# A change to a kernel

A Trainium2 kernel in raw Bass for eight cores. Each change is traced through the code before it is run; then its result is given, and at the end why.

## The inputs

From the reference program:

~~~python
D_MODEL = 1024
BATCH = 16
SEQ = 2048
DEPTH = 2
DEC_BATCH = 32
DEC_SEQ = 64
PAST_LEN = 4096
CHUNK = 64
GMLP_CHUNK = 128
GMLP_GROUPS = 4
GMLP_WIDTH = D_MODEL
GMLP_GROUP_DIM = GMLP_WIDTH // GMLP_GROUPS
HGRN_EXPAND = 128
HGRN_HEADS = D_MODEL // HGRN_EXPAND
HGRN_DK = HGRN_EXPAND
HGRN_DV = D_MODEL // HGRN_HEADS
HGRN_QK_WIDTH = HGRN_HEADS * HGRN_DK
HGRN_WIDTH = HGRN_HEADS * HGRN_DV
HGRN_BLOCK = 16
N_BRANCH = 2
IN_SIZES = (GMLP_WIDTH, GMLP_WIDTH, GMLP_WIDTH, HGRN_QK_WIDTH, HGRN_QK_WIDTH, HGRN_WIDTH, HGRN_WIDTH, D_MODEL, D_MODEL)
IN_COLS = sum(IN_SIZES)
EPS = 1e-6
kernel_name = "gmlp_hgrn2_gated_streaming_step"
def setup_inputs(seed: int = 0) -> dict:
    key = jax.random.key(seed)
    ks = jax.random.split(key, 24)
    nrm = jax.random.normal
    D = D_MODEL
    return {
        "x_prompt": nrm(ks[0], (BATCH, SEQ, D), jnp.float32),
        "x_sample": nrm(ks[1], (DEC_BATCH, DEC_SEQ, D), jnp.float32),
        "state_hgrn": 0.5 * nrm(ks[2], (DEPTH, DEC_BATCH, HGRN_HEADS, HGRN_DK, HGRN_DV), jnp.float32),
        "c_prompt": nrm(ks[3], (BATCH, D), jnp.float32),
        "c_sample": nrm(ks[4], (DEC_BATCH, D), jnp.float32),
        "w_ada": 0.5 * D ** -0.5 * nrm(ks[5], (DEPTH, D, 3 * D), jnp.float32),
        "b_ada": 0.01 * nrm(ks[6], (DEPTH, 3 * D), jnp.float32),
        "norm_g": 1.0 + 0.05 * nrm(ks[7], (DEPTH, D), jnp.float32),
        "w_in": D ** -0.5 * nrm(ks[8], (DEPTH, D, IN_COLS), jnp.float32),
        "ln_v_g": 1.0 + 0.05 * nrm(ks[9], (DEPTH, GMLP_WIDTH), jnp.float32),
        "ln_v_b": 0.01 * nrm(ks[10], (DEPTH, GMLP_WIDTH), jnp.float32),
        "w_s": 0.5 * GMLP_CHUNK ** -0.5 * nrm(ks[11], (DEPTH, GMLP_GROUPS, GMLP_CHUNK, GMLP_CHUNK), jnp.float32),
        "b_s": 1.0 + 0.1 * nrm(ks[12], (DEPTH, GMLP_GROUPS, GMLP_CHUNK), jnp.float32),
        "lb_raw": nrm(ks[13], (DEPTH, HGRN_QK_WIDTH), jnp.float32),
        "gnorm_g": 1.0 + 0.05 * nrm(ks[14], (DEPTH, HGRN_WIDTH), jnp.float32),
        "w_pa": GMLP_WIDTH ** -0.5 * nrm(ks[15], (DEPTH, GMLP_WIDTH, D), jnp.float32),
        "w_pb": HGRN_WIDTH ** -0.5 * nrm(ks[16], (DEPTH, HGRN_WIDTH, D), jnp.float32),
        "w_o": D ** -0.5 * nrm(ks[17], (DEPTH, D, D), jnp.float32),
        "final_g": 1.0 + 0.05 * nrm(ks[18], (D,), jnp.float32),
    }
~~~

## The kernel

This version passes the check below. Parts that the changes do not touch are left out, as marked.

~~~python
import numpy as np
import ml_dtypes
from contextlib import ExitStack
import concourse.bass as bass
import concourse.mybir as mybir
from concourse.bass_utils import run_bass_kernel_spmd
F32 = mybir.dt.float32
BF16 = mybir.dt.bfloat16
U32 = mybir.dt.uint32
AF = mybir.ActivationFunctionType
ALU = mybir.AluOpType
EPS = 1e-6
D = 1024
NT = 9
NPT = 8
NW = 3
NBLK = 30
B_Q, B_ZB, B_F, B_I, B_V, B_U, B_ZA, B_MRG, B_O, B_ADA = 0, 2, 4, 6, 8, 10, 12, 14, 22, 24
class Tick:
    def __init__(self, sem, p, s=None, first=2 * NPT, step=1):
        self.sem, self.p, self.s, self.first, self.step = sem, p, p if s is None else s, first, step
    def at(self, rnd, k):
        return self.step * (min(rnd, self.first) * self.p + max(0, rnd - self.first) * self.s + k)
# ... lines 24 to 28 left out
UNITS = unit_list()
UNIT_OF = {tl: u for u, tl in enumerate(UNITS)}
NU = len(UNITS)
def shape_of(t):
    if t < NPT:
        return dict(p=True, T=512, NB=4, seq=t // 4, first=t % 4 == 0, last=t % 4 == 3, segs=[(0, 512, t // 4)])
    return dict(p=False, T=256, NB=2, seq=None, first=True, last=True, segs=[(i * 64, i * 64 + 64, 2 + i) for i in range(4)])
def weight_order():
    out = []
# ... lines 38 to 50 stand in the diff
    dram_out = lambda name, shape, dt=F32: nc.dram_tensor(name, list(shape), dt, kind="ExternalOutput").ap()
    xp_d = dram_in("xp", [NPT, 128, 8, 512])
    xs_d = dram_in("xs", [128, 8, 256])
    cT = dram_in("cT", [128, 8, 6])
    s0 = dram_in("s0", [2, 4, 128, 8, 128])
    wall = dram_in("wall", [2, NBLK, 128, 8 * 512])
# ... lines 57 to 64 stand in the diff
    yp_d = dram_out("yp", [NPT, 128, 8, 512])
    ys_d = dram_out("ys", [128, 8, 256])
# ... lines 67 to 69 left out
    wsc = nc.dram_tensor("wsc", [2, NBLK, 128, 8 * 512], BF16).ap()
    bspd = nc.dram_tensor("bspd", [4, 128, D], F32).ap()
    with ExitStack() as es:
        def sb(name, shape, dt=F32):
            return es.enter_context(nc.sbuf_tensor("sb_" + name, list(shape), dt))
        def sem(name):
            return es.enter_context(nc.semaphore(name))
        xT = [sb(f"x{i}", [128, 8, 512]) for i in range(2)]
        hT = [sb(f"h{i}", [128, 8, 512], BF16) for i in range(2)]
        wb = [sb(f"wb{i}", [128, 8, 512], BF16) for i in range(NW)]
        S = sb("S", [128, 2, 8, 128]); Zb = sb("Zb", [128, 2, 8, 128], BF16)
        vtok = sb("vtok", [128, 4, 1024], BF16); itok = sb("itok", [128, 4, 1024], BF16)
        kdT = sb("kdT", [128, 4, 1024], BF16); szb = sb("szb", [128, 4, 1024], BF16)
        gu = sb("gu", [128, 8, 512], BF16); ktl = sb("ktl", [128, 8, 512], BF16)
        qx = sb("qx", [128, 8, 4, 192], BF16); kd = sb("kd", [128, 4, 512], BF16)
        fr = sb("fr", [128, 8, 512])
        ATs = sb("ATs", [128, 2, 4, 128], BF16); sq = sb("sq", [128, 2, 512])
        xn = sb("xn", [128, 2, 512]); xa = sb("xa", [128, 3, 512]); rT = sb("rT", [128, 512])
        WTs = sb("WTs", [128, 4, 512], BF16); Bsp = sb("Bsp", [128, 8, 128])
# ... lines 89 to 91 left out
        pv = sb("pv", [128, 2, 64]); fg = sb("fg", [128, 8]); mod = sb("mod", [128, 2, 24, 6])
        cTs = sb("cTs", [128, 8, 6]); scb = sb("scb", [128, 8, 6], BF16)
        lbv = sb("lbv", [128, 8]); lnoml = sb("lnoml", [128, 8]); bk = sb("bk", [128, 2, 8])
        st6 = sb("st6", [128, 4, 2, 2, 3]); mv = sb("mv", [128, 4, 2]); rsv = sb("rsv", [128, 4])
        ss = sb("ss", [128, 8, 4]); rg = sb("rg", [128, 8, 4]); mhalf = sb("mhalf", [128, 4])
        pbank = [es.enter_context(nc.psum_tensor(f"pb{i}", [128, 512], F32)) for i in range(8)]
# ... lines 98 to 103 stand in the diff
        bcb = itok[:, 2:4, :].rearrange("p a b -> p (a b)").bitcast(F32)
# ... lines 105 to 121 left out
        full = sem("psum_full")
        t_q = tick("silu_q", 16, 8); t_zb = tick("silu_zb", 8, 4); t_e = tick("exp_f", 8); t_L = tick("ln_f", 8)
# ... lines 124 to 132 left out
        t_fy = tick("x_final", 8, first=NT); t_mod = tick("mod", 0); t_dc = tick("dve_const", 0); t_su = tick("setup", 0)
        t_lf = tick("log_f", 8, first=NPT); t_arg = tick("k_arg", 8); t_df = tick("frame_diffs", 4); t_kd = tick("kd", 8, 16)
# ... lines 135 to 154 stand in the diff
            held = set()
            freed = [None] * 8
            st = dict(clock=0, full=0, w=-1)
            def bank(tag, tick_, value, hold=False):
                i = min((j for j in range(8) if j not in held), key=lambda j: stamp[j])
                st["clock"] += 1
                stamp[i] = st["clock"]
                if hold:
                    held.add(i)
                if freed[i] is not None:
                    e.wait_ge(freed[i][0].sem, freed[i][1])
                freed[i] = (tick_, value)
                where[tag] = i
                return pbank[i]
            def unhold(tag):
                held.discard(where[tag])
                st["clock"] += 1
                stamp[where[tag]] = st["clock"]
            def closes(tag, ins):
                st["full"] += 1
                nfull[tag] = st["full"]
                ins.then_inc(full, 1)
# ... lines 177 to 183 stand in the diff
            def mod_mm(pm, col, src):
                for j in range(4):
                    for kc in range(8):
                        ins = e.matmul(pm[:, col + j * 6:col + j * 6 + 6], lhsT=src[:, kc, j * 128:(j + 1) * 128], rhs=scb[:, kc, :], start=kc == 0, stop=kc == 7)
                return ins
# ... lines 189 to 202 left out
            for u, (t, l) in enumerate(UNITS):
                q = shape_of(t)
                T, NB = q["T"], q["NB"]
# ... lines 206 to 209 left out
                def fm_group(tag, w_, j, src, tick_, value, hold=False, chunks=False):
                    p_ = bank(tag, tick_, value, hold)
                    for kc in range(8):
                        if chunks:
                            e.wait_ge(t_h.sem, t_h.at(u, (kc + 1) * ns))
                        ins = e.matmul(p_[:, :T], lhsT=w_[:, kc, j * 128:(j + 1) * 128], rhs=src[:, kc, :T], start=kc == 0, stop=kc == 7)
                    closes(tag, ins)
                def tok_group(tag, w_, tb, tick_, value):
                    p_ = bank(tag, tick_, value)
# ... lines 219 to 235 stand in the diff
                        w, w_ = weights()
# ... lines 237 to 261 stand in the diff
                for h in range(8):
                    if h % 4 == 0:
                        w, w_ = weights()
# ... lines 265 to 271 stand in the diff
                        k = half * NB + tb
# ... lines 273 to 278 stand in the diff
                    for tb in range(4):
                        ins = e.transpose(pt[:, tb * 128:(tb + 1) * 128], kd[:, h % 4, tb * 128:(tb + 1) * 128], identb[:])
                    closes(("kt", u, h), ins)
# ... lines 282 to 314 left out
                def outputs(k):
# ... lines 316 to 319 left out
                    for i in range(4):
# ... lines 321 to 323 left out
                        if q["p"]:
                            ins = e.matmul(o_, lhsT=qx[:, h, b, 0:128], rhs=Zb[:, b % 2, h, :], start=False, stop=True)
                        else:
                            e.matmul(po[0:64, i * 128:(i + 1) * 128], lhsT=qx[:, h, b, 0:64], rhs=Zb[:, 0, h, :], start=False, stop=True)
                            ins = e.matmul(po[64:128, i * 128:(i + 1) * 128], lhsT=qx[:, h, b, 64:128], rhs=Zb[:, 1, h, :], start=False, stop=True, tile_position=(0, 64))
                    closes(("o", u, k), ins)
                def yT(h):
                    pt = bank(("yT", u, h), t_yT, t_yT.at(u, h + 1))[:, :].bitcast(BF16)
                    e.wait_ge(t_yb.sem, t_yb.at(u, 4 * (2 * (NB - 1) + h // 4) + 4))
# ... lines 333 to 340 stand in the diff
                        if d == 0:
# ... lines 342 to 346 left out
                    else:
# ... lines 348 to 352 left out
                        else:
# ... lines 354 to 356 left out
                            p_ = bank(("sp", u, fc), t_s, t_s.at(u, fc + 1))
                            for tb in range(NB):
                                ins = e.matmul(p_[:, tb * 128:(tb + 1) * 128], lhsT=vtok[:, tb, fc * 128:(fc + 1) * 128],
                                               rhs=WTs[:, 2 * var + l, (fc // 2) * 128:(fc // 2 + 1) * 128], start=True, stop=True)
# ... lines 361 to 366 stand in the diff
                    if d >= 4 and d % 2 == 0 and (d - 4) // 2 <= NS:
# ... lines 368 to 397 left out
                for dcc in range(8):
                    if dcc % 4 == 0:
                        w, w_ = weights()
# ... lines 401 to 405 left out
                if u + 1 < NU and UNITS[u + 1][0] == t:
# ... lines 407 to 413 stand in the diff
            def rstd(tag, tk, rnd, T):
                e.activation(out=rT[:, :T], in_=pbank[where[tag]][:, :T], func=AF.Ln, scale=1.0, bias=EPS)._wait_ge(full, nfull[tag]).then_inc(tk.sem, 1)
# ... lines 416 to 438 left out
            for u, (t, l) in enumerate(UNITS):
                q = shape_of(t)
                T, NB = q["T"], q["NB"]
# ... lines 442 to 449 left out
                for k in range(2 * NB):
                    half, tb = k // NB, k % NB
                    e.activation(out=szb[:, tb, half * 512:(half + 1) * 512], in_=pbank[where[("zb", u, k)]][:, :], func=AF.Silu)._wait_ge(full, nfull[("zb", u, k)]).then_inc(t_zb.sem, 1)
                if u and UNITS[u - 1][1] == 1:
# ... lines 454 to 460 stand in the diff
                        e.wait_ge(t_rel.sem, t_rel.at(u, s - 1))
                        e.activation(out=ktl[:, s - 2, :T], in_=W(r)[:, :T], func=AF.Exp, scale=1.0, bias=lnoml[:, s - 2:s - 1] if l else 0.0)._wait_ge(t_arg.sem, t_arg.at(u, s - 1)).then_inc(t_ek.sem, 1)
# ... lines 463 to 497 left out
                for d in range(ND):
                    if d < 2 * NB:
                        tb, half = d // 2, d % 2
                        if tb >= 2:
                            e.wait_ge(t_vn.sem, t_vn.at(u, tb - 1))
                        elif not q["p"] and l == 1:
                            e.wait_ge(d_vo, 32)
# ... lines 505 to 510 stand in the diff
                        if fc >= 2:
                            e.wait_ge(t_ya.sem, t_ya.at(u, fc - 1))
                        e.activation(out=E(fc % 2)[:, :T], in_=pbank[where[("za", u, fc)]][:, :T], func=AF.Silu)._wait_ge(full, nfull[("za", u, fc)]).then_inc(t_z.sem, 1)
# ... lines 514 to 523 left out
                for dc in range(8):
                    for j in range(2):
# ... lines 526 to 528 left out
                        elif dc == 0 and j == 0:
                            e.wait_ge(t_vn.sem, t_vn.at(u, NB if q["p"] else 4))
# ... lines 531 to 537 stand in the diff
                elif u + 1 < NU:
                    norm_rstd(u + 1)
                    for c in range(8):
                        h_chunk(u + 1, c)
# ... lines 542 to 555 stand in the diff
                e.tensor_tensor(out=mod[:, l, n0:n1, :], in0=pbank[where[tag]][:, 0:n * 6].rearrange("p (a b) -> p a b", b=6),
                                in1=pv[:, l, n0:n1].unsqueeze(2).to_broadcast([128, n, 6]), op=ALU.add).then_inc(t_mod.sem, 1)
            def mod_scale(l, seen):
                e.scalar_tensor_tensor(out=mod[:, l, 8:16, :], in0=mod[:, l, 8:16, :], scalar=1.0,
# ... lines 560 to 565 stand in the diff
                e.wait_ge(t_rn.sem, t_rn.at(u, 2))
# ... lines 567 to 571 left out
            def final(t):
                T = shape_of(t)["T"]
# ... lines 574 to 580 left out
            for u, (t, l) in enumerate(UNITS):
                q = shape_of(t)
                T, NB, segs = q["T"], q["NB"], q["segs"]
                NS, ns = 2 * NB, len(segs)
# ... lines 585 to 610 stand in the diff
                    if s < 8:
                        if s >= 2:
                            e.wait_ge(t_ek.sem, t_ek.at(u, s - 1))
                        e.tensor_tensor(out=W(r)[:, :T], in0=pbank[where[("f", u, s)]][:, :T], in1=L(r)[:, :T], op=ALU.add)._wait_ge(t_L.sem, t_L.at(u, s + 1)).then_inc(t_w.sem, 1)
# ... lines 615 to 622 left out
                    if s < 8:
# ... lines 624 to 630 left out
                        e.tensor_tensor(out=halves(C(r)[:, :T]), in0=halves(C(r)[:, :T]), in1=dd[:, s, :NB, 0:4:2].unsqueeze(3).to_broadcast([128, NB, 2, 64]), op=ALU.subtract)._wait_ge(t_ext.sem, t_ext.at(u, s + 1)).then_inc(t_rel.sem, 1)
                    if s >= 6:
                        k = 2 * (s - 6) + 1
# ... lines 634 to 644 stand in the diff
                    late = 128 if q["p"] else 64
                    wide = lambda p0, p1, c0, c1: maskA[p0:p1, c0:c1].unsqueeze(1).to_broadcast([p1 - p0, 2, c1 - c0])
                    for pair in range(2):
                        e.copy_predicated(out=at[pair][:, :, 32:late], mask=wide(0, 128, 0, late - 32), data=pa[pair][:, :, 0:late - 32])._wait_ge(full, nfull[("A", u, k, pair)]).then_inc(t_at.sem, 1)
# ... lines 649 to 673 left out
                for d in range(ND):
                    if 1 <= d <= 2 * NB:
# ... lines 676 to 681 stand in the diff
                        e.wait_ge(t_lv.sem, t_lv.at(u, 2 * tb + 2))
                        if q["p"]:
                            e.tensor_scalar(out=vtok[:, tb, :], in0=gvt[tb % 2], scalar1=mv[:, tb, 0:1], scalar2=rsv[:, tb:tb + 1], op0=ALU.subtract, op1=ALU.mult).then_inc(t_vn.sem, 1)
# ... lines 685 to 699 left out
                    if d >= 2 * NB + 8:
                        fc = d - 2 * NB - 8
                        if fc == 0:
                            e.wait_ge(d_bs.sem, d_bs.at(u, 1))
                        if fc >= 2:
                            e.wait_ge(t_ya.sem, t_ya.at(u, fc - 1))
                        e.scalar_tensor_tensor(out=blocks(C(fc % 2)[:, :T]), in0=blocks(pbank[where[("sp", u, fc)]][:, :T]), scalar=pv[:, l, 40 + fc:41 + fc],
# ... lines 707 to 714 stand in the diff
                        if k == 1:
# ... lines 716 to 721 left out
                split = u + 1 < NU and UNITS[u + 1][0] != t
                if split:
                    normed(u + 1)
# ... lines 725 to 731 stand in the diff
                        e.scalar_tensor_tensor(out=x_[:, dcc, c0:c1], in0=pbank[where[("wo", u, dcc)]][:, c0:c1], scalar=mod[:, l, 16 + dcc, sq_:sq_ + 1],
                                               in1=x_[:, dcc, c0:c1], op0=ALU.mult, op1=ALU.add).then_inc(t_xu.sem, 1)
                if u + 1 < NU and not split:
# ... lines 735 to 749 stand in the diff
                        e.wait_ge(tk.sem, tk.at(rnd, 2 * (c - 2)))
                    e.tensor_tensor(out=xa[:, 0 if c == 0 else 1 + c % 2, :T], in0=x_[:, c, :T], in1=x_[:, c, :T], op=ALU.mult).then_inc(tk.sem, 1)
                    if c:
                        e.tensor_tensor(out=xa[:, 0, :T], in0=xa[:, 0, :T], in1=xa[:, 1 + c % 2, :T], op=ALU.add)._wait_ge(tk.sem, tk.at(rnd, 2 * c)).then_inc(tk.sem, 1)
            def norm_sums(u):
                t, l = UNITS[u]
                if u:
                    e.wait_ge(full, nfull[("norm", u - 1)])
# ... lines 758 to 765 stand in the diff
                sums(xT[t % 2], shape_of(t)["T"], t_ns, u)
            def final_sums(t):
                u1 = UNIT_OF[(t, 1)]
# ... lines 769 to 778 stand in the diff
                T, NB = q["T"], q["NB"]
# ... lines 780 to 784 left out
                if not q["p"] and l == 0:
# ... lines 786 to 798 stand in the diff
                    if q["p"]:
                        e.tensor_tensor(out=dd[:, hs, :NB, 4:6], in0=dd[:, hs, :NB, 3:4].to_broadcast([128, 4, NB, 2]), in1=dd[:, hs, :NB, 0:4:2], op=ALU.subtract).then_inc(t_df.sem, 1)
# ... lines 801 to 816 left out
                for s in range(8):
# ... lines 818 to 823 left out
                        diffs(0)
# ... lines 825 to 837 stand in the diff
                            crossed(2 + d)
                    if d >= 2 and d % 2 == 0 and (d - 2) // 2 < NB:
                        tb = (d - 2) // 2
                        e.tensor_scalar(out=rsv[:, tb:tb + 1], in0=mv[:, tb, 1:2], scalar1=EPS, scalar2=None, op0=ALU.add)._wait_ge(t_bn.sem, t_bn.at(u, 3 * tb + 3)).then_inc(t_lv.sem, 1)
                        e.tensor_tensor(out=rsv[:, tb:tb + 1], in0=rsv[:, tb:tb + 1], in1=mhalf[:, 0:1], op=ALU.pow)._wait_ge(t_lv.sem, t_lv.at(u, 2 * tb + 1)).then_inc(t_lv.sem, 1)
                    if d >= 6 and d % 2 == 0 and (d - 6) // 2 < NS:
# ... lines 844 to 878 stand in the diff
                fin = UNITS[u - 1][0] if u and UNITS[u - 1][1] == 1 else None
                for i in range(24):
# ... lines 881 to 891 stand in the diff
                    if i == 4 and not q["p"]:
                        e.wait_ge(full, nfull[("wo", u - 1, 7)])
# ... lines 894 to 915 left out
                    if not q["p"] and i == 18:
# ... lines 917 to 919 left out
                        e.dma_start(out=ss_out[l, 2], in_=ktl[:, :, 256:512].bitcast(F32)).then_inc(d_so, 16)
                        e.dma_start(out=ss_out[l, 3], in_=szb[:, 2:4, :].rearrange("p a b -> p (a b)").bitcast(F32).rearrange("p (h v) -> p h v", h=8)).then_inc(d_so, 16)
# ... lines 922 to 928 stand in the diff
            e.wait_ge(d_y[1], 16 * 4)
# ... lines 930 to 942 left out
    c, full, none = (s_ <= t_)[:32, :32].astype(np.float32), np.ones((32, 32)), np.zeros((32, 32))
    maskf = np.block([[full, full, full, none, c], [c, full, full, none, none],
                      [none, none, none, full, c], [none, none, none, c, none]])
    return dict(identb=identb, tril=(s_ <= t_).astype(np.float32), maskf=np.ascontiguousarray(maskf, dtype=np.float32))
def host_weights(w_ada, b_ada, norm_g, w_in, ln_v_g, ln_v_b, w_s, b_s, lb_raw, gnorm_g, w_pa, w_pb, w_o, final_g):
# ... lines 948 to 955 left out
    wall = np.ascontiguousarray(cols.reshape(2, 8, 128, NBLK, 512).transpose(0, 3, 2, 1, 4)).reshape(2, NBLK, 128, 8 * 512)
    fm = lambda v: np.ascontiguousarray(f(v).reshape(-1, 128).T)
    pv = np.empty((128, 2, 64), np.float32)
# ... lines 959 to 962 left out
    bct = np.empty((2, 2, 128, D), np.float32)
# ... lines 964 to 966 left out
    wst = np.zeros((2, 2, 128, 4, 128), np.float32)
    wst[0] = np.transpose(w_s, (0, 3, 1, 2))
    blk = np.transpose(w_s[:, :, 0:64, 0:64], (0, 3, 1, 2))
    wst[1, :, 0:64, :, 0:64] = blk
    wst[1, :, 64:128, :, 64:128] = blk
# ... lines 972 to 978 stand in the diff
    return y.transpose(2, 1, 0).reshape(y.shape[2], D)
def core_inputs(core, x_prompt, x_sample, state_hgrn, c_prompt, c_sample, shared):
    xp = np.asarray(x_prompt[2 * core:2 * core + 2], np.float32).reshape(NPT, 512, D)
# ... lines 982 to 1006 left out
~~~

## The check

Each version is built for the chip and then run in the instruction-level simulator with its race detector on. The run must end, and the outputs must be finite and agree with the reference within bounds. A version can fail by a data race, a semaphore race, a deadlock, NaN or inf, wrong values, a read of memory that it has not written, or a refusal by the build. The simulator fills memory that was never written with NaN and refuses most reads of bytes that still belong to an earlier tile. The race detector takes semaphore waits and drains, with what follows from them, as order. Queue order serves between TensorE's matmuls and transposes, except in the row-tile case below; on another engine it does not order a compute instruction's write after an earlier compute instruction's read, whatever the distance. It also counts as data races, when nothing orders them, two engines on one PSUM bank and 32-partition quadrant, reads included; two matmuls from different row tiles of one tiling mode into one bank and quadrant; and two Pool instructions in which different Q7 cores both read or both write the same 16 partitions, the cores being counted from each operand's start partition. A wait on an engine's compute instruction covers its earlier compute instructions. Most reads of SBUF or PSUM bytes last written under another tensor's name are refused, padding included.

## Change 1, to the kernel above

~~~diff
--- before.py
+++ after.py
@@ -38,13 +38,14 @@
     for u, (t, l) in enumerate(UNITS):
         for i in range(24):
             out.append((l, i))
-            if u == 1 and i < 6:
-                out.append((1, B_ADA + i))
+            if u == 1 and i in ADA_AFTER:
+                out.append((1, B_ADA + ADA_AFTER.index(i)))
     return out
-def cast_groups(l):
-    if l == 0:
-        return [(0, 1), (1, 1)] + [(b, 2) for b in range(2, 24, 2)]
-    return [(b, 2) for b in range(B_ADA, 30, 2)] + [(b, 2) for b in range(0, 24, 2)]
+ADA_AFTER = [1, 3, 5, 7, 11, 13]
+def is_cast(u, b):
+    return b >= B_ADA or u in (0, 2) or (u in (1, 3) and b % 2 == 1)
+def is_kept(u, b):
+    return b < B_ADA and ((u in (0, 2) and b % 2 == 0) or (u in (1, 3) and b % 2 == 1))
 def build_nc():
     nc = bass.Bass("TRN2", target_bir_lowering=False)
     dram_in = lambda name, shape, dt=F32: nc.dram_tensor(name, list(shape), dt, kind="ExternalInput").ap()
@@ -57,8 +58,7 @@
     pv_d = dram_in("pv", [128, 2, 64])
     fg_d = dram_in("fg", [128, 8])
     bct = dram_in("bct", [2, 2, 128, D])
-    wst = dram_in("wst", [4, 128, 512])
-    bsr = dram_in("bsr", [4, 128, 512])
+    spw_d = dram_in("spw", [128, 8, 512])
     identb_d = dram_in("identb", [128, 128], BF16)
     tril_d = dram_in("tril", [128, 128])
     maskf_d = dram_in("maskf", [128, 160])
@@ -98,6 +98,7 @@
         E, L, W, C = (lambda r, k=k: fr[:, 2 * k + r, :] for k in range(4))
         gvt = [fr[:, 2:4, :].rearrange("p a b -> p (a b)"), fr[:, 4:6, :].rearrange("p a b -> p (a b)")]
         gate = [fr[:, 2, :], fr[:, 3, :], fr[:, 4, :], fr[:, 5, :]]
+        gu4 = gu[:, :, :].rearrange("p (a c) t -> p a (c t)", a=4)
         mT = vtok[:, :, :].rearrange("p a b -> p (a b)").rearrange("p (c t) -> p c t", c=8)
         ybT = kdT[:, :, :].rearrange("p a b -> p (a b)").rearrange("p (c t) -> p c t", c=8)
         bcg = vtok[:, 2:4, :].rearrange("p a b -> p (a b)").bitcast(F32)
@@ -135,20 +136,35 @@
         t_q2 = tick("q_cross", 8, 0); t_rg = tick("o_mean", 8, 4); t_rp = tick("o_rstd", 8, 4)
         t_zu = tick("z_gu", 8); t_ns = tick("norm_sums", 15, first=NU); t_fs = tick("final_sums", 15, first=NT)
         t_lv = tick("v_rstd", 8, 4); t_S0 = tick("S_zero", 0)
-        d_c = sem("d_const"); d_k = sem("d_setup"); d_ada = [sem(f"d_ada{i}") for i in range(6)]
-        d_cast = {(l, g): sem(f"d_cast{l}_{g[0]}") for l in range(2) for g in cast_groups(l)}
-        d_w = [sem(f"d_w{i}") for i in range(NW)]; d_x = [sem("d_x0"), sem("d_x1")]; d_y = [sem("d_y0"), sem("d_y1")]
+        d_cT = sem("d_cT"); d_pv = sem("d_pv"); d_c = sem("d_const"); d_k = sem("d_setup"); d_ada = [sem(f"d_ada{i}") for i in range(6)]
+        d_p = [sem(f"d_cast{i}") for i in range(NW)]; d_st = [sem(f"d_kept{i}") for i in range(NW)]
+        d_w = [sem(f"d_w{i}") for i in range(NW)]; d_x00 = sem("d_x00"); d_x = [sem("d_x0"), sem("d_x1")]; d_y = [sem("d_y0"), sem("d_y1")]
         d_bo = sem("d_bsp_out"); d_bs = tick("d_bsp", 1, step=16); d_sp = [sem("d_sp0"), sem("d_sp1")]
         d_s0 = sem("d_s0"); d_so = sem("d_so"); d_bc = sem("d_bc"); d_vo = sem("d_vo")
         order = weight_order()
-        loaded, count = [], [0] * NW
-        for w in range(len(order)):
-            count[w % NW] += 16
-            loaded.append(count[w % NW])
-        cast_of = {(l, b): d_cast[(l, g)] for l in range(2) for g in cast_groups(l) for b in range(g[0], g[0] + g[1])}
+        unit_w, first_w = [], []
+        for u in range(NU):
+            first_w.append(len(unit_w))
+            unit_w += [u] * (24 + (6 if u == 1 else 0))
+        pos = {}
+        landed, kept, in_wsc, n_p, n_w, n_st = [], {}, {}, [0] * NW, [0] * NW, [0] * NW
+        for w, (l, b) in enumerate(order):
+            i = w % NW
+            pos[(unit_w[w], b)] = w
+            if is_cast(unit_w[w], b):
+                n_p[i] += 16
+                landed.append((d_p[i], n_p[i]))
+            else:
+                n_w[i] += 16
+                landed.append((d_w[i], n_w[i]))
+            if is_kept(unit_w[w], b):
+                n_st[i] += 16
+                kept[w] = (d_st[i], n_st[i])
+                in_wsc[(l, b)] = kept[w]
         where, nfull, used = {}, {}, {}
-        ada_land = [vtok, itok, kdT, gu, ktl, szb]
-        ada_view = [a[:, :, :].rearrange("p a b -> p (a b)").rearrange("p (c t) -> p c t", c=8) for a in ada_land]
+        ada_land = [a[:, :, :].rearrange("p a b -> p (a b)") for a in (vtok, itok, kdT, gu, ktl)] + [fr[:, 4:8, :].rearrange("p a b -> p (a b)").bitcast(BF16)]
+        bsp_out = [a[:, 2 * k:2 * k + 2, :].rearrange("p a b -> p (a b)").bitcast(F32).rearrange("p (c t) -> p c t", c=8) for a in (vtok, gu4) for k in range(2)]
+        ada_view = [a.rearrange("p (c t) -> p c t", c=8) for a in ada_land]
         block = es.enter_context(nc.Block())
         def pe_prog(e):
             stamp = [0] * 8
@@ -177,7 +193,7 @@
             def weights():
                 st["w"] += 1
                 w = st["w"]
-                e.wait_ge(d_w[w % NW], loaded[w])
+                e.wait_ge(*landed[w])
                 return w, wb[w % NW]
             def done(w):
                 used[w] = st["full"]
@@ -219,17 +235,12 @@
                     for kc in range(8):
                         ins = e.matmul(p_[:, :], lhsT=h_[:, kc, tb * 128:(tb + 1) * 128], rhs=w_[:, kc, :], start=kc == 0, stop=kc == 7)
                     closes(tag, ins)
-                ada = dict(i=0)
-                def ada_block():
-                    if u != 1:
+                def ada_block(b):
+                    if u != 1 or b not in ADA_AFTER:
                         return
-                    i = ada["i"]
-                    ada["i"] += 1
-                    if i == 0:
-                        bank(("mod", 1), t_mod, 5, hold=True)
+                    i = ADA_AFTER.index(b)
                     w, w_ = weights()
-                    ins = mod_mm(pbank[where[("mod", 1)]], i * 24, w_)
-                    closes(("ada", i), ins)
+                    closes(("ada", i), mod_mm(bank(("ada", i), t_mod, 5 + i), 0, w_))
                     done(w)
                 for h in range(8):
                     if h % 4 == 0:
@@ -237,25 +248,25 @@
                     fm_group(("q", u, h), w_, h % 4, h_, t_q, t_q.at(u, (h + 1) * nq), chunks=h == 0)
                     if h % 4 == 3:
                         done(w)
-                        ada_block()
-                if u == 0:
-                    pg = bank(("mod", 0, 1), t_mod, 4, hold=True)
-                    for b in range(2):
-                        e.wait_ge(d_ada[4 + b], 16)
-                        ins = mod_mm(pg, b * 24, ada_view[4 + b])
-                    closes(("mod", 0, 1), ins)
-                    unhold(("mod", 0, 1))
-                    e.wait_ge(t_su.sem, 16)
-                    for v in range(4):
-                        p_ = bank(("rows", v), t_su, 16 + 8 * (v + 1))
-                        closes(("rows", v), e.matmul(p_[:, :], lhsT=onesD[:], rhs=xT[1][:, v, :], start=True, stop=True))
+                        ada_block(h // 4)
                 for half in range(2):
                     w, w_ = weights()
                     for tb in range(NB):
                         k = half * NB + tb
                         tok_group(("zb", u, k), w_, tb, t_zb, t_zb.at(u, k + 1))
                     done(w)
-                    ada_block()
+                    ada_block(2 + half)
+                if u == 0:
+                    pg = bank(("mod", 0, 1), t_mod, 3, hold=True)
+                    for b in range(2):
+                        e.wait_ge(d_ada[4 + b], 16)
+                        ins = mod_mm(pg, b * 24, ada_view[4 + b])
+                    closes(("mod", 0, 1), ins)
+                    unhold(("mod", 0, 1))
+                    e.wait_ge(t_su.sem, 4)
+                    for v in range(4):
+                        p_ = bank(("rows", v), t_su, 4 + 8 * (v + 1))
+                        closes(("rows", v), e.matmul(p_[:, :], lhsT=onesD[:], rhs=xT[1][:, v, :], start=True, stop=True))
                 if u and UNITS[u - 1][1] == 1:
                     tf = UNITS[u - 1][0]
                     stat(("final", tf), t_fs, tf, shape_of(tf)["T"])
@@ -265,7 +276,7 @@
                     fm_group(("f", u, h), w_, h % 4, h_, t_w, t_w.at(u, h + 1))
                     if h % 4 == 3:
                         done(w)
-                        ada_block()
+                        ada_block(4 + h // 4)
                 for half in range(2):
                     w, w_ = weights()
                     for tb in range(NB):
@@ -273,6 +284,7 @@
                         tk = t_ia if k % 2 == 0 else t_id
                         tok_group(("i", u, k), w_, tb, tk, tk.at(u, k // 2 + 1))
                     done(w)
+                    ada_block(6 + half)
                 def kt(h):
                     e.wait_ge(t_kd.sem, t_kd.at(u, (h + 1) * (1 if q["p"] else 2)))
                     pt = bank(("kt", u, h), t_kt, t_kt.at(u, h + 1))[:, :].bitcast(BF16)
@@ -333,8 +345,6 @@
                     for tb in range(NB):
                         ins = e.transpose(pt[:, tb * 128:(tb + 1) * 128], szb[:, tb, h * 128:(h + 1) * 128], identb[:])
                     closes(("yT", u, h), ins)
-                if u == 1:
-                    unhold(("mod", 1))
                 ND = 2 * NB + 16
                 for d in range(ND):
                     if d < 2 * NB:
@@ -361,6 +371,7 @@
                             closes(("sp", u, fc), ins)
                         if fc % 4 == 3:
                             done(w)
+                            ada_block(10 + (d - 2 * NB) // 4)
                     if 1 <= d <= 4:
                         kt(2 * d - 2)
                         kt(2 * d - 1)
@@ -407,7 +418,7 @@
                     stat(("norm", u + 1), t_ns, u + 1, T)
             stat(("final", 8), t_fs, 8, 256)
         def act_prog(e):
-            e.wait_ge(d_c, 16 * 6)
+            e.wait_ge(d_cT, 16)
             e.activation(out=scb[:], in_=cTs[:], func=AF.Silu).then_inc(t_cst.sem, 1)
             e.activation(out=lbv[:], in_=lbv[:], func=AF.Sigmoid)._wait_ge(t_dc.sem, 2).then_inc(t_cst.sem, 1)
             e.activation(out=lnoml[:], in_=lbv[:], func=AF.Ln, scale=-1.0, bias=1.0)._wait_ge(t_cst.sem, 2).then_inc(t_cst.sem, 1)
@@ -454,7 +465,6 @@
                     final_rstd(UNITS[u - 1][0])
                 if u == 0:
                     e.wait_ge(t_cst.sem, 3)
-                    e.wait_ge(d_bo, 64)
                 for s in range(10):
                     r = s % 2
                     if s >= 2:
@@ -505,6 +515,8 @@
                         e.activation(out=gvt[tb % 2][:, half * 512:(half + 1) * 512], in_=pbank[where[("v", u, d)]][:, :], func=AF.Gelu_apprx_tanh)._wait_ge(full, nfull[("v", u, d)]).then_inc(t_gv.sem, 1)
                     elif d < 2 * NB + 8:
                         fc = d - 2 * NB
+                        if u == 0 and fc == 0:
+                            e.wait_ge(d_bo, 64)
                         e.activation(out=gu[:, fc, :T], in_=pbank[where[("u", u, fc)]][:, :T], func=AF.Gelu_apprx_tanh)._wait_ge(full, nfull[("u", u, fc)]).then_inc(t_gu.sem, 1)
                     else:
                         fc = d - 2 * NB - 8
@@ -531,7 +543,7 @@
                         e.activation(out=gate[k % 4][:, :T], in_=pbank[where[("g", u, k)]][:, :T], func=AF.Tanh, scale=0.5)._wait_ge(full, nfull[("g", u, k)]).then_inc(t_gt.sem, 1)
                 if split:
                     if u == 1:
-                        e.wait_ge(t_mod.sem, 7)
+                        e.wait_ge(t_mod.sem, 11)
                     norm_rstd(u + 1)
                     for c in range(8):
                         h_chunk(u + 1, c)
@@ -542,14 +554,13 @@
             final_rstd(8)
         def dve_prog(e):
             e.memset(onesD[:], 1.0 / D).then_inc(t_dc.sem, 1)
-            e.wait_ge(d_c, 16 * 6)
+            e.wait_ge(d_pv, 16)
             e.tensor_tensor(out=lbv[:], in0=pv[:, 1, 56:64], in1=pv[:, 0, 56:64], op=ALU.subtract).then_inc(t_dc.sem, 1)
             e.memset(rmask[:], 1.0).then_inc(t_dc.sem, 1)
             e.memset(rmask[:, 0:512:128], 0.0)._wait_ge(t_dc.sem, 3).then_inc(t_dc.sem, 1)
             e.memset(rmask[:, 512:768:64], 0.0).then_inc(t_dc.sem, 1)
             e.memset(mhalf[:], -0.5).then_inc(t_dc.sem, 1)
             e.memset(ATs[:], 0.0).then_inc(t_dc.sem, 1)
-            e.tensor_copy(out=maskA[:], in_=maskf[:]).then_inc(t_dc.sem, 1)
             e.tensor_scalar(out=bk[:], in0=pv[:, :, 48:56], scalar1=float(D), scalar2=None, op0=ALU.mult).then_inc(t_dc.sem, 1)
             def mod_in(l, tag, n0, n1):
                 n = n1 - n0
@@ -560,6 +571,9 @@
                                        in1=pv[:, l, 24:32].unsqueeze(2).to_broadcast([128, 8, 6]), op0=ALU.add, op1=ALU.mult)._wait_ge(t_mod.sem, seen).then_inc(t_mod.sem, 1)
             def mod_gate(l, seen):
                 e.tensor_scalar(out=mod[:, l, 16:24, :], in0=mod[:, l, 16:24, :], scalar1=0.5, scalar2=None, op0=ALU.mult)._wait_ge(t_mod.sem, seen).then_inc(t_mod.sem, 1)
+            def ada_in(i):
+                e.wait_ge(full, nfull[("ada", i)])
+                mod_in(1, ("ada", i), 4 * i, 4 * i + 4)
             def normed(u):
                 t, l = UNITS[u]
                 T = shape_of(t)["T"]
@@ -585,26 +599,30 @@
                 nq = 2 if q["p"] else 1
                 x_ = xT[t % 2]
                 if u == 0:
+                    e.wait_ge(d_c, 16 * 4)
+                    e.tensor_copy(out=maskA[:], in_=maskf[:]).then_inc(t_dc.sem, 1)
+                    e.wait_ge(d_k, 16)
+                    for v in range(4):
+                        w4 = xT[1][:, v, :].rearrange("p (g t) -> p g t", g=4)
+                        e.tensor_tensor(out=w4, in0=w4, in1=tril[:].unsqueeze(1).to_broadcast([128, 4, 128]), op=ALU.mult).then_inc(t_su.sem, 1)
+                    for v in range(4):
+                        e.tensor_copy(out=WTs[:, v, :], in_=xT[1][:, v, :])._wait_ge(t_su.sem, 4).then_inc(t_dc.sem, 1)
                     e.wait_ge(full, nfull[("mod", 0, 1)])
-                    e.tensor_tensor(out=mod[:, 0, 16:24, :], in0=pbank[where[("mod", 0, 1)]][:, 0:48].rearrange("p (a b) -> p a b", b=6),
-                                    in1=pv[:, 0, 16:24].unsqueeze(2).to_broadcast([128, 8, 6]), op=ALU.add).then_inc(t_mod.sem, 1)
+                    mod_in(0, ("mod", 0, 1), 16, 24)
                     mod_gate(0, 3)
-                    e.wait_ge(d_k, 16 * 8)
-                    for v in range(4):
-                        for g in range(4):
-                            e.tensor_tensor(out=xT[1][:, v, g * 128:(g + 1) * 128], in0=xT[1][:, v, g * 128:(g + 1) * 128], in1=tril[:], op=ALU.mult).then_inc(t_su.sem, 1)
-                    for v in range(4):
-                        e.tensor_copy(out=WTs[:, v, :], in_=xT[1][:, v, :])._wait_ge(t_su.sem, 16).then_inc(t_dc.sem, 1)
                     for v in range(4):
                         e.wait_ge(full, nfull[("rows", v)])
                         for fc in range(8):
                             g = fc // 2
-                            e.scalar_tensor_tensor(out=fr[:, 2 * v + fc // 4, (fc % 4) * 128:(fc % 4 + 1) * 128], in0=pbank[where[("rows", v)]][:, g * 128:(g + 1) * 128],
+                            e.scalar_tensor_tensor(out=bsp_out[v][:, fc, :], in0=pbank[where[("rows", v)]][:, g * 128:(g + 1) * 128],
                                                    scalar=bk[:, v % 2, fc:fc + 1], in1=xT[1][:, 4 + v, g * 128:(g + 1) * 128], op0=ALU.mult, op1=ALU.add).then_inc(t_su.sem, 1)
                 if u and UNITS[u - 1][1] == 1:
                     final(UNITS[u - 1][0])
                 if not q["p"] and l == 0:
                     e.memset(ATs[:], 0.0).then_inc(t_dc.sem, 1)
+                if u == 1:
+                    ada_in(0)
+                    ada_in(1)
                 e.wait_ge(t_q.sem, t_q.at(u, 8 * nq))
                 for s in range(10):
                     r = s % 2
@@ -634,11 +652,8 @@
                         if k < 2 * NB:
                             half, tb = k // NB, k % NB
                             e.tensor_copy(out=itok[:, tb, half * 512:(half + 1) * 512], in_=pbank[where[("i", u, k)]][:, :])._wait_ge(full, nfull[("i", u, k)]).then_inc(t_id.sem, 1)
-                if u == 1:
-                    e.wait_ge(full, nfull[("ada", 5)])
-                    mod_in(1, ("mod", 1), 0, 24)
-                    mod_scale(1, 5)
-                    mod_gate(1, 5)
+                    if u == 1 and s in (7, 9):
+                        ada_in(2 if s == 7 else 3)
                 def masked(k):
                     pa = [pbank[where[("A", u, k, pair)]][:, 0:320].rearrange("p (i x) -> p i x", x=160) for pair in range(2)]
                     at = [ATs[:, k % 2, 2 * pair:2 * pair + 2, :] for pair in range(2)]
@@ -676,6 +691,8 @@
                         tb, half = (d - 1) // 2, (d - 1) % 2
                         e.bn_stats(st6[:, tb, half], gvt[tb % 2][:, half * 512:(half + 1) * 512])._wait_ge(t_gv.sem, t_gv.at(u, d)).then_inc(t_bn.sem, 1)
                         if half:
+                            if u == 0 and tb == 0:
+                                e.wait_ge(d_bo, 64)
                             e.bn_aggr(mv[:, tb, :], st6[:, tb].rearrange("p k o j -> p (k o) j"))._wait_ge(t_bn.sem, t_bn.at(u, 3 * tb + 2)).then_inc(t_bn.sem, 1)
                     if d >= 3 and d % 2 == 1 and (d - 3) // 2 < NB:
                         tb = (d - 3) // 2
@@ -707,8 +724,13 @@
                                                in1=Bsp[:, fc, :].unsqueeze(1).to_broadcast([128, NB, 128]), op0=ALU.mult, op1=ALU.add)._wait_ge(full, nfull[("sp", u, fc)]).then_inc(t_s.sem, 1)
                         e.wait_ge(t_zu.sem, t_zu.at(u, fc + 1))
                         e.tensor_tensor(out=gu[:, fc, :T], in0=C(fc % 2)[:, :T], in1=E(fc % 2)[:, :T], op=ALU.mult)._wait_ge(t_s.sem, t_s.at(u, fc + 1)).then_inc(t_ya.sem, 1)
+                    if u == 1 and d in (2 * NB + 7, 2 * NB + 15):
+                        ada_in(4 if d == 2 * NB + 7 else 5)
                 for h in range(4):
                     y_feat(h)
+                if u == 1:
+                    mod_scale(1, 10)
+                    mod_gate(1, 10)
                 for dc in range(8):
                     for j in range(2):
                         k = 2 * dc + j
@@ -725,7 +747,7 @@
                 if u == 0:
                     e.wait_ge(t_mod.sem, 4)
                 if u == 1:
-                    e.wait_ge(t_mod.sem, 7)
+                    e.wait_ge(t_mod.sem, 12)
                 for dcc in range(8):
                     e.wait_ge(full, nfull[("wo", u, dcc)])
                     for (c0, c1, sq_) in segs:
@@ -735,15 +757,23 @@
                     normed(u + 1)
             final(8)
         def pool_prog(e):
-            casts = [(l, g) for l in range(2) for g in cast_groups(l)]
-            at = [0]
-            def cast(n):
-                for l, (b, m) in casts[at[0]:at[0] + n]:
-                    e.dma_start(out=wsc[l, b:b + m], in_=wall[l, b:b + m]).then_inc(d_cast[(l, (b, m))], 16)
-                at[0] += n
+            nxt = [0]
+            def casts(u, i):
+                w = pos[(u, i)] if i >= 0 else first_w[u] - 1
+                if w + 1 < len(order) and order[w + 1][1] >= B_ADA:
+                    w += 1
+                for w in range(nxt[0], min(w + NW, first_w[4] - 1) + 1):
+                    l, b = order[w]
+                    if is_cast(unit_w[w], b):
+                        if w >= NW:
+                            e.wait_ge(full, used[w - NW])
+                            if w - NW in kept:
+                                e.wait_ge(*kept[w - NW])
+                        e.dma_start(out=wb[w % NW][:, :, :].rearrange("p a b -> p (a b)"), in_=wall[l, b]).then_inc(d_p[w % NW], 16)
+                    nxt[0] = w + 1
             def ada_loads(b0, b1):
                 for b in range(b0, b1):
-                    e.dma_start(out=ada_land[b][:, :, :].rearrange("p a b -> p (a b)"), in_=wall[0, B_ADA + b]).then_inc(d_ada[b], 16)
+                    e.dma_start(out=ada_land[b], in_=wall[0, B_ADA + b]).then_inc(d_ada[b], 16)
             def sums(x_, T, tk, rnd):
                 for c in range(8):
                     if c >= 3:
@@ -758,8 +788,10 @@
                 fin = [k for k in range(NT) if UNIT_OF[(k, 1)] + 1 <= u - 1]
                 if fin:
                     e.wait_ge(full, nfull[("final", fin[-1])])
-                if l == 0:
-                    e.wait_ge(d_x[t % 2], 16 * (t // 2 + 1))
+                if u == 0:
+                    e.wait_ge(d_x00, 16)
+                elif l == 0:
+                    e.wait_ge(d_x[t % 2], 16 * (t // 2 + t % 2))
                 else:
                     u0 = UNIT_OF[(t, 0)]
                     e.wait_ge(t_xu.sem, t_xu.at(u0, 8 * len(shape_of(t)["segs"])))
@@ -769,10 +801,11 @@
                 e.wait_ge(full, nfull[("norm", min(u1 + 1, NU - 1))])
                 e.wait_ge(t_xu.sem, t_xu.at(u1, 8 * len(shape_of(t)["segs"])))
                 sums(xT[t % 2], shape_of(t)["T"], t_fs, t)
+            e.dma_start(out=xT[0][:, :, :], in_=xp_d[0]).then_inc(d_x00, 16)
             ada_loads(0, 4)
-            cast(1)
+            casts(0, -1)
+            e.dma_start(out=xT[1][:, :, :], in_=spw_d[:, :, :]).then_inc(d_k, 16)
             ada_loads(4, 6)
-            cast(5)
             norm_sums(0)
             for u, (t, l) in enumerate(UNITS):
                 q = shape_of(t)
@@ -786,13 +819,10 @@
                     e.wait_ge(full, nfull[("wo", u - 1, 7)])
                     e.memset(kd[:], 0.0).then_inc(t_S0.sem, 1)
                     e.wait_ge(t_S0.sem, 5)
-                if u == 0:
-                    e.wait_ge(t_q.sem, t_q.at(0, 4))
-                    cast(2)
-                if u == 1:
-                    cast(4)
+                casts(u, 0)
                 if u and UNITS[u - 1][1] == 1:
                     final_sums(UNITS[u - 1][0])
+                casts(u, 3)
                 def diffs(half):
                     hs = slice(4 * half, 4 * half + 4)
                     e.wait_ge(t_ext.sem, t_ext.at(u, 4 * half + 4))
@@ -825,13 +855,16 @@
                     if s >= 6:
                         decayed(2 * (s - 6))
                         decayed(2 * (s - 6) + 1)
-                    if u == 0 and s % 2:
-                        cast(1)
+                    if s in (3, 7):
+                        casts(u, 4 + s // 4)
                 diffs(1)
                 for h in range(4) if q["p"] else ():
                     crossed(h)
+                casts(u, 7)
                 ND = 2 * NB + 16
                 for d in range(ND):
+                    if d >= 2 * NB and d % 4 == 0:
+                        casts(u, 9 + (d - 2 * NB) // 4)
                     if 2 <= d <= 5:
                         decayed(2 + d)
                         if q["p"]:
@@ -844,35 +877,43 @@
                         k = (d - 6) // 2
                         e.tensor_scalar(out=ss[:, k, :], in0=ss[:, k, :], scalar1=1.0 / 128, scalar2=EPS, op0=ALU.mult, op1=ALU.add)._wait_ge(t_sq.sem, t_sq.at(u, 4 * k + 4)).then_inc(t_rg.sem, 1)
                         e.tensor_tensor(out=rg[:, k, :], in0=ss[:, k, :], in1=mhalf[:], op=ALU.pow)._wait_ge(t_rg.sem, t_rg.at(u, k + 1)).then_inc(t_rp.sem, 1)
-                    if u < 2 and d >= 6 and d % 2 == 0:
-                        cast(1)
                     if d >= 2 * NB + 8:
                         fc = d - 2 * NB - 8
                         e.wait_ge(t_gu.sem, t_gu.at(u, fc + 1))
                         e.tensor_tensor(out=E(fc % 2)[:, :T], in0=E(fc % 2)[:, :T], in1=gu[:, fc, :T], op=ALU.mult)._wait_ge(t_z.sem, t_z.at(u, fc + 1)).then_inc(t_zu.sem, 1)
+                casts(u, 13)
                 if u + 1 < NU:
+                    if UNITS[u + 1][0] == t:
+                        casts(u, 21)
                     norm_sums(u + 1)
+                casts(u, 23)
             final_sums(8)
         def sp_prog(e):
-            e.dma_start(out=cTs[:], in_=cT[:, :, :]).then_inc(d_c, 16)
-            e.dma_start(out=pv[:], in_=pv_d[:, :, :]).then_inc(d_c, 16)
+            e.dma_start(out=cTs[:], in_=cT[:, :, :]).then_inc(d_cT, 16)
+            e.dma_start(out=pv[:], in_=pv_d[:, :, :]).then_inc(d_pv, 16)
             e.dma_start(out=fg[:], in_=fg_d[:, :]).then_inc(d_c, 16)
             e.dma_start(out=tril[:], in_=tril_d[:, :]).then_inc(d_c, 16)
             e.dma_start(out=identb[:], in_=identb_d[:, :]).then_inc(d_c, 16)
             e.dma_start(out=maskf[:], in_=maskf_d[:, :]).then_inc(d_c, 16)
-            e.dma_start(out=xT[0][:, :, :], in_=xp_d[0]).then_inc(d_x[0], 16)
-            for v in range(4):
-                e.dma_start(out=xT[1][:, v, :], in_=wst[v]).then_inc(d_k, 16)
-                e.dma_start(out=xT[1][:, 4 + v, :], in_=bsr[v]).then_inc(d_k, 16)
+            def keep(w):
+                if w in kept:
+                    l, b = order[w]
+                    e.wait_ge(*landed[w])
+                    e.dma_start(out=wsc[l, b], in_=wb[w % NW][:, :, :].rearrange("p a b -> p (a b)")).then_inc(kept[w][0], 16)
             w = 0
             def load(n):
                 nonlocal w
                 for w in range(w, w + n):
                     l, b = order[w]
-                    e.wait_ge(cast_of[(l, b)], 16)
-                    if w >= NW:
-                        e.wait_ge(full, used[w - NW])
-                    e.dma_start(out=wb[w % NW][:, :, :].rearrange("p a b -> p (a b)"), in_=wsc[l, b]).then_inc(d_w[w % NW], 16)
+                    if not is_cast(unit_w[w], b):
+                        e.wait_ge(*in_wsc[(l, b)])
+                        if w >= NW:
+                            e.wait_ge(full, used[w - NW])
+                            if w - NW in kept:
+                                e.wait_ge(*kept[w - NW])
+                        e.dma_start(out=wb[w % NW][:, :, :].rearrange("p a b -> p (a b)"), in_=wsc[l, b]).then_inc(d_w[w % NW], 16)
+                    if w:
+                        keep(w - 1)
                 w += 1
             for u, (t, l) in enumerate(UNITS):
                 q = shape_of(t)
@@ -881,11 +922,11 @@
                     if i == 2 and u:
                         e.wait_ge(t_s.sem, t_s.at(u, 0))
                         e.dma_start(out=Bsp[:, :, :].rearrange("p a b -> p (a b)"), in_=bspd[(0 if q["p"] else 2) + l]).then_inc(d_bs.sem, 16)
-                    if i == 3 and u == 0:
-                        e.wait_ge(t_su.sem, 16 + 32)
+                    if i == 8 and u == 0:
+                        e.wait_ge(t_su.sem, 4 + 32)
                         for v in range(4):
-                            e.dma_start(out=bspd[v].rearrange("p (a b) -> p a b", a=2), in_=fr[:, 2 * v:2 * v + 2, :]).then_inc(d_bo, 16)
-                    if i == 9 and u == 0:
+                            e.dma_start(out=bspd[v].rearrange("p (a b) -> p a b", a=8), in_=bsp_out[v]).then_inc(d_bo, 16)
+                    if i == 11 and u == 0:
                         e.wait_ge(d_bo, 64)
                         e.dma_start(out=Bsp[:, :, :].rearrange("p a b -> p (a b)"), in_=bspd[0]).then_inc(d_bs.sem, 16)
                         e.dma_start(out=xT[1][:, :, :], in_=xp_d[1]).then_inc(d_x[1], 16)
@@ -922,7 +963,7 @@
                     if q["p"] and q["last"] and i == 18:
                         e.wait_ge(t_S.sem, t_S.at(u, 32))
                         e.dma_start(out=sp_out[l, q["seq"]], in_=S[:, l]).then_inc(d_sp[l], 16)
-                    load(2 if u == 1 and i < 6 else 1)
+                    load(2 if u == 1 and i in ADA_AFTER else 1)
             e.wait_ge(t_fy.sem, t_fy.at(8, 8))
             e.dma_start(out=ys_d[:, :, :], in_=xT[0][:, :, 0:256]).then_inc(d_y[0], 16)
             e.wait_ge(d_y[0], 16 * 5)
@@ -972,7 +1013,8 @@
     bsr = np.empty((2, 2, 128, 512), np.float32)
     bsr[0] = b_s.reshape(2, 1, 512)
     bsr[1] = np.concatenate([b_s[:, :, 0:64], b_s[:, :, 0:64]], axis=2).reshape(2, 1, 512)
-    return dict(wall=wall, pv=pv, fg=fm(final_g), bct=bct, wst=wst.reshape(4, 128, 512), bsr=bsr.reshape(4, 128, 512))
+    spw = np.concatenate([wst.reshape(4, 128, 512), bsr.reshape(4, 128, 512)]).transpose(1, 0, 2)
+    return dict(wall=wall, pv=pv, fg=fm(final_g), bct=bct, spw=np.ascontiguousarray(spw))
 def feature_major(x):
     return np.ascontiguousarray(x.T.reshape(8, 128, -1).transpose(1, 0, 2))
 def token_major(y):
~~~

### Trace

1. Hunks in order.
 - weight_order and helpers: ada blocks for layer 1 follow blocks 1, 3, 5, 7, 11, 13 of u=1; `is_cast`, `is_kept` are new.
 - Inputs: `spw` replaces `wst`, `bsr`.
 - Views and semaphores: `gu4`, `bsp_out`, `ada_land[5]` on `fr[:, 4:8]`; `d_cT`, `d_pv`, `d_x00`, `d_p`, `d_st`, `landed`, `kept`.
 - PE: one bank per ada block; setup matmuls moved behind zb.
 - ACT: `d_bo` wait moved to fc 0 of gelu u; `t_mod` 11.
 - DVE: setup moved up within u=0, `ada_in`, `d_bo` wait before `bn_aggr`, `t_mod` 10 and 12.
 - Pool: casts straight into `wb`. SP: `keep`, reloads from `wsc`, `Bsp` traffic at i=8 and 11.

2. Weight positions. u=0 holds w=0..23. In u=1, i0=24, i1=25, ada0=26, ada1=29, i5=31, ada2=32, ada3=35, i11=39, ada4=40, ada5=43, i23=53. The `t_mod 7` work sat at u=1 before unit 2, so layer 1 begins at u=2. Layer 0 is then cast in u=0 (even blocks kept) and its odd blocks cast and kept in u=1; layer 1 likewise in 2 and 3. By u=4 `in_wsc` has all 48 entries, and even loads in u=1 find entries from u=0.

3. Can a slot be overwritten early? Pool casts w=3 after `full, used[0]` and `kept[0]`. SP loads w=27 after `used[24]`; w=24 is not kept. w=28 into slot 1 waits `kept[25]`. PE waited `*landed[w]` before `used[w]`, which covers the earlier write. Both readers of a slot are thus behind each overwrite.

4. Can a wait on `d_p` or `d_st` be met by another increment? `d_p[0]` rises to 16 for w=0; the increment for w=3 is issued after PE's use and SP's store of w=0. Store w=6 raises `d_st[0]` only after cast 3 waited `kept[0]`. Two transfers never fly on one of these semaphores, which the Trainium skill's DMA page gives as the danger.

5. Does Pool starve PE? `casts(0,-1)` gives w 0..2, `casts(0,0)` w=3, `casts(0,3)` up to 6 (waits `used[3]`, second zb half, whose banks wait for ACT's `t_q`). s=3 gives 7, s=7 gives 8, `casts(0,7)` 10, d=8 gives 12 after `used[9]`, d=12 gives 13, d=16 gives 14, d=20 gives 15, then 16. PE needs w=12 at d=16 and 13 at d=20, both already issued. `norm_sums(1)` precedes w=17 and waits only `d_x[1]`, loaded by SP at i=11.

6. u=1 is tighter. `casts(1,3)`: pos 28, next is ada 29, so up to 32. s=7: pos 31, ada 32, so 34 and 35, behind `used[32]` (ada2). The bank of ada2 is that of f0, released by `t_w`. DVE at s=6, 7 copies i1 and i3 (w=33, an SP load); w=34 is first needed at s=8. i7 reuses the bank of ada2, released by `t_mod` 7, which `ada_in(2)` raises at s=7, before DVE wants i7 at s=9. d=8: 39 and 40, behind `used[37]`, PE's d=7. d=16: 42 and 43; DVE wants ada5 at d=23. No cycle appears.

7. Does SP block Pool? Cast w needs `keep(w-3)`, executed in SP's load of w-2. SP's load(27) waits `used[24]` only. In u=3, `norm_sums(4)` waits `d_x[0]` 16 with casts only through i=16; SP's reload of `xT[0]` stands in left-out lines between i=4 and i=18. The last `keep` before i=18 is that of i=16, not kept there, so a reload up to that point is likely reachable. Its exact index is not visible.

8. `t_mod` counts: the first block and scale give 2, `mod_in(0, ..., 16, 24)` 3 (the bank value is now 3), gate 4, ada 0..5 give 5..10 (`5 + i`), scale 11, gate 12. ACT waits 11, DVE 12. Each ada bank holds 24 columns from 0, read as `0:n * 6` with n=4. The several start flags in one bank follow finished groups, so cleared bits, by the PSUM page of the Trainium skill, harm nothing.

9. `d_x`: t=1 waits 16, t=2 16, t=3 32, t=8 64; even loads after t=0 are four. The counts agree, with `d_x00` for t=0.

10. Setup data. `t_su` is 4 after four in-place multiplies, rows release at 12, 20, 28, 36; SP waits 36. `w4` is written after `d_k` and `d_c` 64, so `tril` and both halves of `spw` are there. `bk` is read behind `full` of rows, which follows `t_su` 4, later than `bk`. `t_dc` still reaches 13 after `WTs`; only 8 and 9 swap meaning. A left-out wait on those two cannot be checked.

11. New aliases. `ada_land[5]` is 4×512 fp32 = 4096 bf16 per partition, the needed size. ACT's E and L live in `fr` 0:4, untouched. W and C come after DVE's wait on `full` of `("mod", 0, 1)`. `szb` is now free, which the earlier zb activations require. `bsp_out` covers `vtok` and `gu`, 1024 fp32 each half; DVE writes them after PE read all ada blocks. The next `vtok` write follows DVE's `d_bo` 64 at d=2, and ACT's first `gu` write follows its own `d_bo` 64. Same-name bytes, so the renaming rule is not met.

12. Does the SP move to i=8 hang? SP has kept 0, 2, 4, 6 by then, and rows need only w 0..3. At i=11 the `xT[1]` reload follows `d_bo`, hence all DVE and PE reads of the setup rows.

13. Split constant waits: ACT reads `cTs` after `d_cT`; `lbv` after `t_dc` 2; DVE reads `pv` after `d_pv`. `identb` on PE is first used behind `t_kd`, downstream of DVE's `d_c` wait. `maskA` is written before any A group exists.

14. Casting fp32 to bf16 is issued from GpSimd, the engine the Trainium skill's DMA page requires; stores and reloads on SP keep bf16. Each operand is legal.

15. The forecast is a pass. The riskiest new access is Pool's overwrite of `wb` while SP stores it, closed by `e.wait_ge(*kept[w - NW])`. What remains is a deadlock through left-out SP waits or `t_dc` values.

Verdict before the run: it passes the check (chance of passing: 77 in 100).

### Result

The version passed the check. It also gave the right result on a Trainium2 chip.

## Why change 1 passed

A near version deadlocked:

~~~text
DeadlockException: Deadlock detected!
simulate(): machine quiescent with 5 timeline(s) still parked — deadlock:
  Core 0: PL waits for PE, PE waits for DVE, DVE waits for PL.
  Core 0: PL is stuck at I-35644 (EventSemaphore, just before kernel.py:771): psum_full (Sem100) is 270 and must be >= 273. PE I-2605 (Matmult, kernel.py:346) would add 1, but comes 5 instructions after I-2600, where PE is stuck; 2456 more instructions would add to it.
[cut]
~~~

From that version to this one (the hunks that bear on the fault; 2 others are left out):

~~~diff
--- before.py
+++ after.py
@@ -760,7 +760,8 @@
             nxt = [0]
             def casts(u, i):
-                if u + i // 24 > 3:
-                    return
-                for w in range(nxt[0], pos[(u + i // 24, i % 24)] + 1):
+                w = pos[(u, i)] if i >= 0 else first_w[u] - 1
+                if w + 1 < len(order) and order[w + 1][1] >= B_ADA:
+                    w += 1
+                for w in range(nxt[0], min(w + NW, first_w[4] - 1) + 1):
                     l, b = order[w]
                     if is_cast(unit_w[w], b):
@@ -856,13 +857,13 @@
                         decayed(2 * (s - 6) + 1)
                     if s in (3, 7):
-                        casts(u, 7 + s // 4)
+                        casts(u, 4 + s // 4)
                 diffs(1)
                 for h in range(4) if q["p"] else ():
                     crossed(h)
-                casts(u, 10)
+                casts(u, 7)
                 ND = 2 * NB + 16
                 for d in range(ND):
                     if d >= 2 * NB and d % 4 == 0:
-                        casts(u, 12 + (d - 2 * NB) // 4)
+                        casts(u, 9 + (d - 2 * NB) // 4)
                     if 2 <= d <= 5:
                         decayed(2 + d)
@@ -881,10 +882,10 @@
                         e.wait_ge(t_gu.sem, t_gu.at(u, fc + 1))
                         e.tensor_tensor(out=E(fc % 2)[:, :T], in0=E(fc % 2)[:, :T], in1=gu[:, fc, :T], op=ALU.mult)._wait_ge(t_z.sem, t_z.at(u, fc + 1)).then_inc(t_zu.sem, 1)
-                casts(u, 16)
+                casts(u, 13)
                 if u + 1 < NU:
                     if UNITS[u + 1][0] == t:
-                        casts(u, 24)
+                        casts(u, 21)
                     norm_sums(u + 1)
-                casts(u, 26)
+                casts(u, 23)
             final_sums(8)
         def sp_prog(e):
~~~

The easiest break is a ring wait in Pool's cast that needs PE work depending on later Pool work. `w = pos[(u, i)]`, the ada step and `w + NW` count the lead in ring positions, so a cast waits only for a block at or before the named one, or for the ada block after it.

The near version named a block three ahead. That fits u=0, where block 15 is w=15 and waits `used[12]`. In u=1 the ada blocks shift block 15 to w=45, which waits `used[42]`, block 13, finished at PE's d=23. Its `casts(u, 12 + ...)` reached block 15 at Pool's d=20, ahead of the k=7 `t_rp` work in that trip.

The message shows Pool needing `psum_full` 273 at 270. Its PE line falls on the `szb` transpose of `yT`. That transpose likely depends, through DVE's `t_yb`, on k=7, closing the printed cycle PL, PE, DVE.

Now d=20 asks for block 12, w=41, so the limit is 44. Pool's casts had already gone through w=43, and w=44 is block 14, which in u=1 is an SP load, so this call issues and waits for nothing. w=45 goes out at `casts(u, 13)`, after the loop. The deciding rule is code: a cast waits `used[w - NW]`, and Pool issues in program order.

The trace in hindsight. The forecast was right. Steps 5 and 6 decided it, by running Pool's cast positions against PE's loop. Two uses of "only" are too strong: `norm_sums(1)` in step 5 also waits for `nfull[("norm", 0)]`, and SP's load of w=27 in step 7 also waits for `in_wsc[(0, 2)]`. Step 6 stopped at w=43 and never placed w=45, whose `used[42]` wait is what the near version hung on; in the passing version it follows the loop. Step 15 named the overwrite of `wb` during SP's store as the riskiest access, while the near run shows that cast placement in u=1 was the tighter point. Step 7 rested on left-out SP lines and step 10 left a `t_dc` wait open; the pass settles both for this version.

To carry over. When an in-order engine prefetches into a ring and extra entries are inserted in one unit, recount the lead in ring positions there. Check that each reuse wait needs no work that the same engine issues later.
